# A change to a kernel

A Trainium2 kernel in raw Bass. Each change is traced through the code before it is run; then its result is given, and at the end why.

## The inputs

From the reference program:

~~~python
D_MODEL = 1024
BATCH = 1
SEQ = 256
DEPTH = 1
DEC_BATCH = 8
DEC_SEQ = 4
PAST_LEN = 2048
PAGE_SIZE = 128
D_RNN = D_MODEL
N_GATE_BLOCKS = 8
GATE_BLOCK = D_RNN // N_GATE_BLOCKS
CONV_A_WIDTH = 4
RG_C = 8.0
D_CONF = D_MODEL
CONF_WIDTH = 31
N_EXPERTS = 32
TOP_K = 4
D_EXPERT = D_MODEL
SWIGLU_LIMIT = 7.0
SWIGLU_ALPHA = 1.702
EPS = 1e-6
D_IN = D_RNN + 2 * D_CONF + 2 * D_MODEL
kernel_name = 'hawk_conformer_moe_parallel_step'
_drawn_inputs = setup_inputs
def setup_inputs(seed: int = 0) -> dict:
    key = jax.random.key(seed)
    ks = jax.random.split(key, 40)
    f32 = jnp.float32
    nrm = lambda k, shape, s: jax.random.normal(k, shape, f32) * s
    L = DEPTH
    lam_u = jax.random.uniform(ks[10], (L, D_RNN), f32, minval=0.9, maxval=0.999)
    lam_s = lam_u ** (1.0 / RG_C)
    return {
        'x_prompt': nrm(ks[0], (BATCH, SEQ, D_MODEL), 1.0),
        'x_sample': nrm(ks[1], (DEC_BATCH, DEC_SEQ, D_MODEL), 1.0),
        'state_conv_a': nrm(ks[2], (L, DEC_BATCH, CONV_A_WIDTH - 1, D_RNN), 1.0),
        'state_h': nrm(ks[3], (L, DEC_BATCH, D_RNN), 0.5),
        'state_conf': nrm(ks[4], (L, DEC_BATCH, CONF_WIDTH - 1, D_CONF), 0.5),
        'g_mix': 1.0 + nrm(ks[5], (L, D_MODEL), 0.02),
        'w_in': nrm(ks[6], (L, D_MODEL, D_IN), D_MODEL ** -0.5),
        'w_conv_a': nrm(ks[7], (L, CONV_A_WIDTH, D_RNN), CONV_A_WIDTH ** -0.5),
        'b_conv_a': nrm(ks[8], (L, D_RNN), 0.02),
        'w_rg_a': nrm(ks[9], (L, N_GATE_BLOCKS, GATE_BLOCK, GATE_BLOCK), GATE_BLOCK ** -0.5),
        'b_rg_a': nrm(ks[11], (L, D_RNN), 0.02),
        'w_rg_x': nrm(ks[12], (L, N_GATE_BLOCKS, GATE_BLOCK, GATE_BLOCK), GATE_BLOCK ** -0.5),
        'b_rg_x': nrm(ks[13], (L, D_RNN), 0.02),
        'rg_lambda': jnp.log(lam_s) - jnp.log1p(-lam_s),
        'w_conf_dw': nrm(ks[14], (L, CONF_WIDTH, D_CONF), CONF_WIDTH ** -0.5),
        'b_conf_dw': nrm(ks[15], (L, D_CONF), 0.02),
        'g_conf_ln': 1.0 + nrm(ks[16], (L, D_CONF), 0.02),
        'b_conf_ln': nrm(ks[17], (L, D_CONF), 0.02),
        'w_conf_pw': nrm(ks[18], (L, D_CONF, D_MODEL), D_CONF ** -0.5),
        'b_conf_pw': nrm(ks[19], (L, D_MODEL), 0.02),
        'w_out': nrm(ks[20], (L, D_MODEL, D_MODEL), D_MODEL ** -0.5),
        'g_ffn': 1.0 + nrm(ks[21], (L, D_MODEL), 0.02),
        'w_router': nrm(ks[22], (L, D_MODEL, N_EXPERTS), D_MODEL ** -0.5),
        'b_router': nrm(ks[23], (L, N_EXPERTS), 0.01),
        'w_gate': nrm(ks[24], (L, N_EXPERTS, D_MODEL, D_EXPERT), D_MODEL ** -0.5),
        'b_gate': nrm(ks[25], (L, N_EXPERTS, D_EXPERT), 0.02),
        'w_up': nrm(ks[26], (L, N_EXPERTS, D_MODEL, D_EXPERT), D_MODEL ** -0.5),
        'b_up': nrm(ks[27], (L, N_EXPERTS, D_EXPERT), 0.02),
        'w_down': nrm(ks[28], (L, N_EXPERTS, D_EXPERT, D_MODEL), D_EXPERT ** -0.5),
        'b_down': nrm(ks[29], (L, N_EXPERTS, D_MODEL), 0.02),
        'g_final': 1.0 + nrm(ks[30], (D_MODEL,), 0.02),
    }
def setup_inputs(seed=0):
    import zlib
    import numpy as np
    out = dict(_drawn_inputs(seed))
    spreads = {}
    factors = {'b_rg_a': 12.833,
     'b_conf_ln': 3.131,
     'b_router': 3.109,
     'b_gate': 6.605,
     'b_up': 8.0,
     'b_down': 6.285,
     'g_final': 21.28,
     'b_rg_x': 5.056}
    for name, (base, spread) in spreads.items():
        noise = np.random.default_rng([zlib.crc32(name.encode()), seed]).standard_normal(out[name].shape)
        drawn = base * np.exp(spread * noise) if base else spread * noise
        out[name] = __import__('jax').numpy.asarray(drawn.astype(out[name].dtype))
    for name, factor in factors.items():
        out[name] = (out[name] * factor).astype(out[name].dtype)
    return out
~~~

## The kernel

This version passes the check below. Parts that the changes do not touch are left out, as marked.

~~~python
from contextlib import ExitStack
import numpy as np
import concourse.bass as bass
from concourse import mybir
from concourse.alu_op_type import AluOpType as ALU
ACT = mybir.ActivationFunctionType
F32 = mybir.dt.float32
BF16 = mybir.dt.bfloat16
I32 = mybir.dt.int32
AX_X = mybir.AxisListType.X
P = 128
D = 1024
NT = D // P
T_P = 256
SEQS, STEPS = 8, 4
T_S = SEQS * STEPS
T = T_P + T_S
TILES = 3
T_PAD = TILES * P
KA, KC = 4, 31
HA, HC = KA - 1, KC - 1
E = 32
CAP = 64
# ... lines 24 to 26 left out
W_DW, W_CA, B_CA, B_RA, B_RX, LAM, B_DW, G_LN, B_LN, B_PW = 0, 31, 35, 36, 37, 38, 39, 40, 41, 42
# ... lines 28 to 32 left out
TILE_ORDER = (2, 0, 1)
BK_GU, BK_D, BK_X, BK_SEL, BK_HT, BK_OUT = 0, 2, 3, 4, 5, 6
# ... lines 35 to 56 left out
JOBS = mixer_jobs()
JOB = {name: j for j, (name, _) in enumerate(JOBS)}
def emptied_before(j, who):
    return sum(w == who for _, w in JOBS[:j + 1])
def build(nc, A, O):
    with ExitStack() as ctx:
        def sb(name, shape, dt=F32):
            return ctx.enter_context(nc.sbuf_tensor(name, shape, dt))
        def sem(name):
            return ctx.enter_context(nc.semaphore(name))
        ring = sb("ring", [P, SLOTS, SLOT])
        acc = sb("acc", [P, TILES, D])
        par = sb("par", [P, NT, N_PAR])
        w_rg = sb("w_rg", [P, 2, NT, P])
        w_rt = sb("w_rt", [P, NT, E])
        b_rt = sb("b_rt", [P, E])
        g_mix = sb("g_mix_c", [P, NT])
        g_ffn = sb("g_ffn_c", [P, NT])
# ... lines 75 to 80 stand in the diff
        stat = sb("stat", [P, 8 * TILES])
        lamw = sb("lamw", [P, 6, NT])
        lg = sb("lg", [P, TILES, E + 4])
        lgr = sb("lgr", [P, TILES, E + 4])
        top = sb("top", [P, TILES, 8])
        mask = sb("mask", [P, TILES, E])
        mask_h = sb("mask_h", [P, TILES, E], BF16)
        comb = sb("comb", [P, TILES, E])
        rank = sb("rank", [P, TILES, E])
        rnk2 = sb("rnk2", [P, TILES, E])
        counts = sb("counts", [P, E + 1], I32)
        cntf = sb("cntf", [P, E + 1])
        WS = 21504
        ws = sb("ws", [P, WS])
        at = [0]
        def take(words):
            at[0] += words
            assert at[0] <= WS, at
            return ws[:, at[0] - words:at[0]]
# ... lines 100 to 130 left out
        st_x = ig_w[:, 0:2 * D].rearrange("p (b d) -> p b d", b=2)
        v_new = ig_w[:, 2 * D:2 * D + NT * T_S].rearrange("p (c t) -> p c t", c=NT)
        xa_new = ga_w[:, TW + 2 * D:TW + 2 * D + NT * SEQS * HA].rearrange("p (c t) -> p c t", c=NT)
        silu = [vx_w[:, TW + c * T:TW + (c + 1) * T] for c in range(NT - 1)] + [sg_w[:, T:2 * T]]
        v_sum = xc_w[:, 2 * T_S * KC:2 * T_S * KC + T]
        v_sq = silu[0:NT - 1] + [sg_w[:, 0:T]]
        at[0] = 0
        h_tok = take(TILES * D).rearrange("p (i d) -> p i d", i=TILES)
        h_cm_w = take(NT * T_PAD)
        h_cm = h_cm_w.rearrange("p (k t) -> p k t", k=NT)
# ... lines 141 to 152 stand in the diff
        u_e = take(D)[0:CAP]
        hid = take(D)[0:CAP]
# ... lines 155 to 164 stand in the diff
        def bank(j):
            return ps[:, j % 8, :]
        s_x = [sem(f"x{i}_loaded") for i in range(TILES)]
        s_par = sem("params_loaded")
        s_sta = sem("conv_a_and_h_state_loaded")
        s_stc = sem("conf_state_loaded")
# ... lines 171 to 177 stand in the diff
        s_wrg = sem("gate_blocks_loaded")
        landed = [sem(f"slot{s}_landed") for s in range(SLOTS)]
        used = sem("chunks_used")
        filled = sem("psum_filled")
# ... lines 182 to 184 left out
        s_const = sem("constants_ready")
        s_seed = sem("constant_seeds_ready")
# ... lines 187 to 211 left out
        s_m = sem("merged_ready")
        s_hn = sem("h_normed")
        s_split = sem("h_parts_cast")
        s_rest = sem("h_rest_ready")
# ... lines 216 to 221 left out
        s_pick = sem("gate_up_bias_picks_ready")
        s_pickd = sem("down_bias_picks_ready")
# ... lines 224 to 238 left out
        s_add = sem("output_added")
# ... lines 240 to 278 left out
        def more_pieces(eng, most, piece, before=None, after=None):
# ... lines 280 to 292 left out
        with nc.Block() as block:
            @block.sync
            def _(sp):
                for i in range(2):
                    sp.dma_start(acc[:, i, :], A["x_prompt"][0, i * P:(i + 1) * P, :]).then_inc(s_x[i], 16)
                sp.wait_ge(s_zero, 1)
                sp.dma_start(acc[0:T_S, 2, :], flat(A["x_sample"])).then_inc(s_x[2], 16)
                for n in range(MIX_CHUNKS):
                    if n == 1:
                        sp.dma_start(sta_rows[0:SEQS * HA, :], flat(A["state_conv_a"][0])).then_inc(s_sta, 16)
                        sp.dma_start(sta_rows[SEQS * HA:SEQS * KA, :], A["state_h"][0]).then_inc(s_sta, 16)
                        sp.dma_start(stc_rows[0:SEQS * HC // 2],
                                     flat(A["state_conf"][0]).rearrange("(h p) d -> p h d", h=2)).then_inc(s_stc, 16)
                        sp.wait_ge(s_par, 160)
                    if n == 4:
                        for m, name in enumerate(("w_rg_a", "w_rg_x")):
                            sp.dma_start(w_rg[:, m], A[name][0].rearrange("n c d -> c n d")).then_inc(s_wrg, 16)
                        sp.dma_start(w_rt[:], A["w_router"][0].rearrange("(p k) e -> p k e", k=NT)).then_inc(s_rt, 16)
                        sp.dma_start(b_rt[:], A["b_router"].to_broadcast([P, E])).then_inc(s_rt, 16)
                        sp.dma_start(g_ffn[:], A["g_ffn"][0].rearrange("(p k) -> p k", k=NT)).then_inc(s_rt, 16)
                    if n >= SLOTS:
                        sp.wait_ge(filled, JOB[LAST_FILL[n - SLOTS]] + 1)
                    for h in range(2):
                        if n < 10:
                            c = w_in_cols(n, h)
                            dst = slot_half(n, h).rearrange("p (k n) -> p k n", k=NT)
                            sp.dma_start(dst, w_in[:, :, c:c + 256]).then_inc(landed[n % SLOTS], 16)
                        elif n < 12:
                            k = 4 * (n - 10) + 2 * h
                            dst = slot_half(n, h).rearrange("p (k n) -> p k n", k=2)
                            sp.dma_start(dst, w_pw[:, k:k + 2, :]).then_inc(landed[n % SLOTS], 16)
                        else:
                            dst = slot_half(n, h).rearrange("p (k n) -> p k n", k=4)
                            cols = slice((n - 12) * 512, (n - 11) * 512)
                            sp.dma_start(dst, w_out[:, 4 * h:4 * h + 4, cols]).then_inc(landed[n % SLOTS], 16)
                def load(e, m, slot, kind, q):
                    if type(m) is int and m < SLOTS:
                        sp.wait_ge(filled, JOB[LAST_FILL[MIX_CHUNKS - SLOTS + m]] + 1)
                    else:
                        sp.wait_ge(used, m - SLOTS + 1)
                    for h in range(2):
# ... lines 334 to 338 left out
                        sp.dma_start(dst, src).then_inc(landed[slot], 16)
# ... lines 340 to 343 left out
                sp.wait_ge(filled, JOB["i7"] + 1)
                for k in range(2):
                    sp.dma_start(early_down[k], w_down[EARLY, :, k * D:(k + 1) * D]).then_inc(s_early, 16)
# ... lines 347 to 349 left out
                sp.wait_ge(filled, JOB["ho1"] + 1)
                sp.wait_ge(s_m, NT)
                for h in range(2):
# ... lines 353 to 360 stand in the diff
                load_early(3)
                sp.wait_ge(filled, JOB["logits1"] + 1)
                load_early(2)
                sp.wait_ge(s_split, 3 * TILES)
                for h in range(2):
                    sp.dma_start(spare[:, h * HALF:(h + 1) * HALF],
# ... lines 367 to 386 left out
                more_pieces(sp, most, load_piece, after=lambda: sp.wait_ge(s_fin, 2 * TILES))
                for i in range(TILES):
                    sp.wait_ge(s_fin, i + 1)
                    dst = O[0][0, i * P:(i + 1) * P, :] if i < 2 else flat(O[1])
                    sp.dma_start(dst, h_tok[0:min(P, T - i * P), i, :]).then_inc(s_end, 16)
                sp.wait_ge(s_end, 48)
            @block.gpsimd
            def _(pool):
                pool.memset(ident[:], 0.0).then_inc(s_seed, 1)
                pool.memset(tri[:], 1.0).then_inc(s_seed, 1)
                pool.memset(ones[:], 1.0 / D).then_inc(s_const, 1)
                pool.memset(ones_h[:], 1.0).then_inc(s_const, 1)
                pool.wait_ge(s_seed, 1)
                pool.affine_select(out=ident[:], in_=ident[:], compare_op=ALU.not_equal, fill=1.0, base=0,
                                   pattern=[[-1, P]], channel_multiplier=1).then_inc(s_const, 1)
                pool.wait_ge(s_seed, 2)
                pool.affine_select(out=tri[:], in_=tri[:], compare_op=ALU.is_gt, fill=0.0, base=0,
# ... lines 404 to 409 stand in the diff
                    pool.dma_start(par_rows[r:r + n, :], A[name][0] if n > 1 else A[name]).then_inc(s_par, 16)
                for c in range(0, NT, 2):
# ... lines 412 to 418 left out
                    if c == 0:
                        pool.wait_ge(empt_v, EV("par"))
                        pool.wait_ge(empt_a, EA("stc3"))
                        pool.wait_ge(filled, JOB["sta"] + 1)
                    else:
                        pool.wait_ge(s_conv, (c - 2) * (KC + 2) + CONV_MID)
                    for cc in (c, c + 1):
# ... lines 426 to 428 left out
                        for t in range(STEPS):
                            ins = pool.tensor_tensor(taps_s[:, cc % 2, :, t, :], v[:, :, t:t + KC], w, ALU.mult)
                        ins.then_inc(s_tap, 1)
                pool.dma_start(O[7][0][:, 0:HC - STEPS, :], A["state_conf"][0][:, STEPS:HC, :]).then_inc(s_store, 16)
# ... lines 433 to 447 left out
                for c in range(1, NT):
# ... lines 449 to 452 left out
                    pool.tensor_tensor(v_sum, vc[:, 0, :] if c == 1 else v_sum, vc[:, c, :], ALU.add).then_inc(s_vsum, 1)
                for c in range(1, NT):
                    pool.wait_ge(s_sqv, c + 1)
                    if c > 1:
                        pool.wait_ge(s_vsq, c - 1)
                    pool.tensor_tensor(v_sq[0], v_sq[0], v_sq[c], ALU.add).then_inc(s_vsq, 1)
# ... lines 459 to 474 stand in the diff
            @block.scalar
            def _(act):
                act.dma_start(g_mix[:], A["g_mix"][0].rearrange("(p k) -> p k", k=NT)).then_inc(s_gain, 16)
                act.wait_ge(s_const, 1)
                act.activation(stat[:, 8 * TILES - 1:], ones[:, 0:1], ACT.Sqrt)
                def empty(name):
                    act.wait_ge(filled, JOB[name] + 1)
                    return bank(JOB[name])
                def square(i, dst, sums):
                    act.activation(dst, acc[:, i, :], ACT.Square, accum_out=stat[:, sums + i:sums + i + 1]).then_inc(s_sq, 1)
# ... lines 485 to 495 left out
                for k in range(0, NT, 2):
                    act.activation(hn[:, k, :], empty(f"hn{k}")[:, 0:T], ACT.Copy, scale=g_mix[:, k:k + 1]).then_inc(empt_a, 1)
                for c in range(NT):
                    z = empty(f"va{c}")
                    act.copy(vx[:, c, HC:HC + T_P], z[:, 0:T_P])
                    act.copy(vx[:, c, HC + T_P:].rearrange("p (s t) -> p s t", s=SEQS)[:, :, HC:],
                             z[:, T_P:T].rearrange("p (s t) -> p s t", s=SEQS)).then_inc(empt_a, 1)
# ... lines 503 to 505 left out
                    act.activation(sg[:, c % 2, :], z[:, 0:T], ACT.Sigmoid).then_inc(empt_a, 1)
# ... lines 507 to 515 left out
                for c in range(NT):
                    z = empty(f"xa{c}")
                    act.copy(xa[:, c, HA:HA + T_P], z[:, 0:T_P])
                    act.copy(xa[:, c, HA + T_P:].rearrange("p (s t) -> p s t", s=SEQS)[:, :, HA:],
                             z[:, T_P:T].rearrange("p (s t) -> p s t", s=SEQS)).then_inc(empt_a, 1)
                for c in range(4):
                    act.activation(gate_a[:, c, :], empty(f"ga{c}")[:, 0:T], ACT.Sigmoid).then_inc(empt_a, 1)
                for name, st, b, r in (("vp", st_v, 0, HC), ("vs", st_v, 1, T_S), ("xp", st_x, 0, HA),
                                       ("xs", st_x, 1, SEQS * HA)):
                    for h in range(2):
                        act.copy(st[0:r, b, h * 512:(h + 1) * 512], empty(f"{name}{h}")[0:r, :]).then_inc(empt_a, 1)
                for c in range(4, NT):
                    act.activation(gate_a[:, c, :], empty(f"ga{c}")[:, 0:T], ACT.Sigmoid).then_inc(empt_a, 1)
# ... lines 529 to 532 left out
                for c in range(4):
                    act.activation(gate_b[:, c, :], empty(f"gb{c}")[:, 0:T], ACT.Sigmoid).then_inc(empt_a, 1)
# ... lines 535 to 537 left out
                for c in range(NT):
                    act.activation(silu[c], vc[:, c, :], ACT.Sigmoid, scale=par[:, c, G_LN:G_LN + 1],
                                   bias=par[:, c, B_LN:B_LN + 1]).then_inc(s_sil, 1)
                for c in (4, 5, 6, 7):
                    act.activation(gate_b[:, c, :], empty(f"gb{c}")[:, 0:T], ACT.Sigmoid).then_inc(empt_a, 1)
                for c in range(NT):
                    act.activation(rt[:, c, :], empty(f"r{c}")[:, 0:T], ACT.Sigmoid,
                                   bias=par[:, c, B_RA:B_RA + 1]).then_inc(empt_a, 1)
                    act.activation(ig[:, c, :], empty(f"i{c}")[:, 0:T], ACT.Sigmoid,
                                   bias=par[:, c, B_RX:B_RX + 1]).then_inc(empt_a, 1)
# ... lines 548 to 557 left out
                act.wait_ge(s_m, NT)
                for h in range(2):
                    act.copy(st_h[0:1 + SEQS, h * 512:(h + 1) * 512], empty(f"ho{h}")[0:1 + SEQS, :]).then_inc(empt_a, 1)
                for n, i in enumerate(TILE_ORDER):
                    act.wait_ge(empt_v, EV(f"out{i}1" if i < 2 else "out2"))
                    square(i, h_tok[:, i, :], 12)
                    root(i, TILES + n + 1, 15)
                    act.wait_ge(s_hn, n + 1)
# ... lines 566 to 572 stand in the diff
                def turned(k, b):
                    act.wait_ge(s_htp, k + 1)
                    act.copy(hid_t[:, b, :, :], ps[:, BK_HT, :].rearrange("p (k s) -> p k s", k=NT)).then_inc(s_hts, 1)
# ... lines 576 to 580 left out
                def selection(g):
                    act.wait_ge(s_stp, g + 1)
                    act.copy(sel_t, ps[:, BK_SEL, 0:T_PAD]).then_inc(s_sts, 1)
                def output(k, d, last_chunk, bk=BK_D):
# ... lines 585 to 588 left out
                    for h in range(2):
                        ins = act.copy(y_e[d * CAP:(d + 1) * CAP, h * 512:(h + 1) * 512], ps[h * CAP:(h + 1) * CAP, bk, :])
                    ins.then_inc(s_y, 1)
                sigmoid(0)
# ... lines 593 to 598 stand in the diff
                        selection(pair - 1)
                    turned(e - 1, 1 - b)
                    sigmoid(e)
# ... lines 602 to 618 left out
                for i in range(TILES):
                    act.wait_ge(s_add, TILES * (E // 2 - 1) + i + 1)
# ... lines 621 to 631 left out
            def _(pe):
                def fill(name):
                    j = JOB[name]
# ... lines 635 to 637 left out
                        if emptied_before(j - 8, "v"):
                            pe.wait_ge(empt_v, emptied_before(j - 8, "v"))
                    return bank(j)
# ... lines 641 to 647 stand in the diff
                    for i in range(TILES):
                        n = min(P, T - i * P)
                        ins = turn(z[:, i * P:i * P + n], x_tok[0:n, i, k::NT])
                    ins.then_inc(filled, 1)
                def w_in_job(name, n, h, i):
                    w = slot_half(n, h).rearrange("p (k n) -> p k n", k=NT)
                    z = fill(name)
                    for k in range(NT):
                        ins = nc.tensor.matmul(z[:, 0:T], w[:, k, i * P:(i + 1) * P], hn[:, k, :],
                                               start=(k == 0), stop=(k == NT - 1))
                    ins.then_inc(filled, 1)
                def turn_rows():
# ... lines 660 to 663 left out
                    ins.then_inc(filled, 1)
# ... lines 665 to 668 left out
                    ins.then_inc(filled, 1)
                    pe.wait_ge(s_stc, 16)
                    rows = SEQS * HC // 2
                    for i in range(4):
# ... lines 673 to 677 left out
                        ins.then_inc(filled, 1)
# ... lines 679 to 696 left out
                for name, r, src in (("vp", HC, lambda c: vx[:, c, T_P:T_P + HC]),
# ... lines 698 to 700 left out
                    for h in range(2):
# ... lines 702 to 704 left out
                        ins.then_inc(filled, 1)
# ... lines 706 to 708 left out
                nc.tensor.matmul(fill("mean")[:, 0:T], ones[:], v_sum, start=True, stop=True).then_inc(filled, 1)
# ... lines 710 to 712 left out
                nc.tensor.matmul(z[:, 0:T], ones[:], v_sq[0], start=True, stop=True).then_inc(filled, 1)
# ... lines 714 to 716 left out
                for c in range(NT):
                    for m, name in enumerate(("r", "i")):
                        z = fill(f"{name}{c}")
                        nc.tensor.matmul(z[:, 0:T], w_rg[:, m, c, :], xc[:, c, :], start=True, stop=True).then_inc(filled, 1)
# ... lines 721 to 724 left out
                for c in range(NT):
# ... lines 726 to 729 left out
                    ins.then_inc(filled, 1)
                pe.wait_ge(s_hs, 1)
                for h in range(2):
# ... lines 733 to 735 left out
                    ins.then_inc(filled, 1)
# ... lines 737 to 740 left out
                pe.wait_ge(s_m, NT)
                def out_rows(i, halves=(0, 1)):
                    for h in halves:
# ... lines 744 to 747 left out
                        ins.then_inc(filled, 1)
# ... lines 749 to 751 left out
                def turn_h(i, warm=0):
                    keep_warm(fill(f"ht{i}a"), warm)
                    pe.wait_ge(s_hn, TILE_ORDER.index(i) + 1)
                    for h in range(2):
# ... lines 756 to 758 left out
                        ins.then_inc(filled, 1)
                def logits(i, warm=0):
# ... lines 761 to 768 left out
                    ins.then_inc(filled, 1)
# ... lines 770 to 775 left out
                ins.then_inc(filled, 1)
# ... lines 777 to 794 left out
                ins.then_inc(filled, 1)
                def gather(k, b):
                    pe.wait_ge(s_sel, k + 1)
# ... lines 798 to 809 stand in the diff
                    if not (type(k) is int and k < 2):
                        pe.wait_ge(s_gc, k)
# ... lines 812 to 819 stand in the diff
                        for h in range(2):
                            for m in range(2):
                                ins = nc.tensor.matmul(ps[m * CAP:(m + 1) * CAP, bk + h, :], x_e[:, b, 2 * q + t, :],
# ... lines 823 to 825 left out
                def gate_up_chunk(b, q, slot, fill, bk=BK_GU, last=None):
                    pe.wait_ge(landed[slot], fill)
                    gate_up_rows(b, q, ring[:, slot, :], q == 3 if last is None else last, bk).then_inc(used, 1)
# ... lines 829 to 848 left out
                def turn_hidden(k):
                    for t in range(NT):
                        ins = turn(ps[:, BK_HT, t * CAP:(t + 1) * CAP], hid[:, t::NT])
                    ins.then_inc(s_htp, 1)
                def down_bias(k, b, bk=BK_D):
                    pe.wait_ge(s_hts, k + 1)
                    pe.wait_ge(s_pickd, k + 1)
                    if not (type(k) is int and k == 0):
                        if bk == BK_D:
                            pe.wait_ge(s_y, k)
# ... lines 859 to 866 stand in the diff
                            ins = nc.tensor.matmul(ps[h * CAP:(h + 1) * CAP, bk, :], hid_t[:, b, k, :],
                                                   w[:, h * 512:(h + 1) * 512], start=False, stop=(k == NT - 1))
                    return ins
                def down_chunk(b, q, slot, fill, bk=BK_D):
                    pe.wait_ge(landed[slot], fill)
                    down_rows(b, 4 * q, [ring[:, slot, t * D:(t + 1) * D] for t in range(4)], bk).then_inc(used, 1)
                def down(k, b, slots, fills):
# ... lines 874 to 876 left out
                def spread_tile(k, g, i, rows=P, bk=None):
                    if i == 0:
                        pe.wait_ge(s_y, k + 1)
                        pe.wait_ge(s_sts, g + 1)
                    if bk is None:
# ... lines 882 to 890 stand in the diff
                def fills_from(m0, n, e=0):
                    return [landed_by(m0 + q, e) for q in range(n)]
                assert JOB["rank"] % 8 != BK_X
# ... lines 894 to 901 stand in the diff
                slots, fills = slots_from(0, 7), fills_from(0, 7)
                gate_up_bias(0, 0)
                pe.wait_ge(s_xe, 1)
# ... lines 905 to 907 left out
                gate_up_bias(1, 1, BK_OUT)
                pe.wait_ge(s_xe, 2)
                gate_up_chunk(1, 0, slots[3], fills[3], BK_OUT)
                pe.wait_ge(s_first, 32)
                gate_up_rows(0, 0, first_gu, True).then_inc(s_gu0, 1)
                for q in range(1, 4):
                    gate_up_chunk(1, q, slots[3 + q], fills[3 + q], BK_OUT)
# ... lines 915 to 920 stand in the diff
                        return slots_from(chunk(e, 0), n), fills_from(chunk(e, 0), n)
                    first = 2 if chunk is gu_chunk else 1
                    return slots_from(chunk(first, 0), n), fills_from(chunk(first, 0), n, since)
# ... lines 924 to 961 left out
                pe.wait_ge(s_add, TILES * (E // 2 - 1))
# ... lines 963 to 965 left out
                def piece(e, n, r):
                    k, g = E + n, E // 2 + n
                    pe.wait_ge(s_add, TILES * g)
# ... lines 969 to 978 left out
            def _(dve):
                steps = [0]
                def link(ins):
                    steps[0] += 1
                    ins.then_inc(ord_v, 1)
                    dve.wait_ge(ord_v, steps[0])
                def full(name):
                    dve.wait_ge(filled, JOB[name] + 1)
                    return bank(JOB[name])
                V = nc.vector
                V.memset(acc[:, 2, :], 0.0).then_inc(s_zero, 1)
# ... lines 990 to 992 left out
                def mean_square(i, n, sums):
                    m = sums + 3 + i
                    dve.wait_ge(s_sq, n)
                    V.tensor_scalar(stat[:, m:m + 1], stat[:, m - 3:m - 2], 1.0 / D, EPS, ALU.mult, ALU.add).then_inc(s_ms, 1)
# ... lines 997 to 1004 left out
                for i in range(TILES):
                    inv = inverse_root(i, i + 1, 0)
# ... lines 1007 to 1031 left out
                def convolve(c, taps, hist, src, dst, w_row, b_row, done):
# ... lines 1033 to 1035 left out
                    for j in range(taps):
                        for n in range(4):
# ... lines 1038 to 1045 left out
                            else:
                                dve.wait_ge(done, base + (4 * (j - 1) + n + 1))
                                V.scalar_tensor_tensor(y, x, w, y, ALU.mult, ALU.add).then_inc(done, 1)
                with dve.Fori(0, NT // 2) as half:
# ... lines 1050 to 1052 left out
                    for j in range(KC):
                        past = 0
                        if j == KC // 2:
                            dve.wait_ge(s_tap, c + 2)
                            for n in range(2):
                                V.tensor_reduce(vc[:, c + n, T_P:].rearrange("p (s t) -> p s t", s=SEQS),
                                                taps_s[:, n], AX_X, ALU.add).then_inc(s_conv, 1)
                            for n in range(2):
                                dve.wait_ge(s_conv, base + (CONV_MID - 3 + n))
                                V.tensor_scalar(vc[:, c + n, T_P:], vc[:, c + n, T_P:], par[:, c + n, B_DW:B_DW + 1], None,
                                                ALU.add).then_inc(s_conv, 1)
# ... lines 1064 to 1066 left out
                        for n in range(2):
                            w = par[:, c + n, W_DW + j:W_DW + j + 1]
                            x, y = vx[:, c + n, j:j + T_P], vc[:, c + n, 0:T_P]
                            if j == 0:
                                V.tensor_scalar(y, x, w, par[:, c + n, B_DW:B_DW + 1], ALU.mult, ALU.add).then_inc(s_conv, 1)
                            else:
                                dve.wait_ge(s_conv, base + (2 * (j - 1) + n + 1 + (past if j != KC // 2 else 0)))
                                V.scalar_tensor_tensor(y, x, w, y, ALU.mult, ALU.add).then_inc(s_conv, 1)
# ... lines 1075 to 1078 left out
                V.tensor_tensor(vc[:, :, :], vc[:, :, :], mean, ALU.subtract).then_inc(empt_v, 1)
# ... lines 1080 to 1083 left out
                V.tensor_scalar(sg[:, 0, :], full("var")[:, 0:T], EPS, None, ALU.add).then_inc(empt_v, 1)
                dve.wait_ge(s_root, TILES + 1)
                link(V.reciprocal(sg[:, 0, :], sg[:, 1, :]))
                inv = sg[:, 0, :].unsqueeze(1).to_broadcast([P, NT, T])
                V.tensor_tensor(vc[:, :, :], vc[:, :, :], inv, ALU.mult).then_inc(s_ln, 1)
# ... lines 1089 to 1098 left out
                V.scalar_tensor_tensor(xc[:, :, :], aa[:, :, :], 1.0, rt[:, :, :], ALU.add, ALU.mult).then_inc(s_w, 1)
# ... lines 1100 to 1109 left out
                V.tensor_tensor_scan(xc_w, xa_w[:, 0:TW], ig_w, 0.0, ALU.mult, ALU.add).then_inc(s_hs, 1)
                dve.wait_ge(s_hs, 1)
                link(V.tensor_tensor(gate_a[:, :, :], gate_a[:, :, :], xc[:, :, :], ALU.mult))
                for c in range(NT):
                    V.scalar_tensor_tensor(mt[:, c, :], full(f"pw{c}")[:, 0:T], par[:, c, B_PW:B_PW + 1], gate_b[:, c, :],
                                           ALU.add, ALU.mult).then_inc(empt_v, 1)
                    dve.wait_ge(empt_v, EV(f"pw{c}"))
                    V.tensor_tensor(mt[:, c, :], mt[:, c, :], gate_a[:, c, :], ALU.add).then_inc(s_m, 1)
                gain = g_ffn[:, :].unsqueeze(2).to_broadcast([P, NT, P])
                def complete(i, halves=(0, 1)):
                    if i == 2:
                        z = full("out2")
                        for c in range(4):
                            a = acc[0:T_S, 2, c * 256:(c + 1) * 256]
                            ins = V.tensor_tensor(a, z[c * T_S:(c + 1) * T_S, 0:256], a, ALU.add)
                        ins.then_inc(empt_v, 1)
                        return
                    for h in halves:
                        a = acc[:, i, h * 512:(h + 1) * 512]
# ... lines 1129 to 1135 stand in the diff
                        V.tensor_tensor(h_cm[:, 4 * h:4 * h + 4, i * P:(i + 1) * P], z, gain[:, 4 * h:4 * h + 4, :],
                                        ALU.mult).then_inc(empt_v, 1)
                def choose(i):
                    V.tensor_tensor(lg[:, i, 0:E], full(f"logits{i}")[:, 0:E], b_rt[:], ALU.add).then_inc(empt_v, 1)
                    dve.wait_ge(empt_v, EV(f"logits{i}"))
                    link(V.max(top[:, i, :], lg[:, i, :]))
                    V.tensor_scalar(stat[:, i:i + 1], top[:, i, 0:1], -1.0, None, ALU.mult).then_inc(s_neg, 1)
                    dve.wait_ge(s_neg, TILE_ORDER.index(i) + 1)
                    link(V.memset(top[:, i, 4:8], -3.0e38))
                    link(V.match_replace(lgr[:, i, :], top[:, i, :], lg[:, i, :], 3.0e38))
# ... lines 1146 to 1163 left out
                take_turned(1)
                choose(1)
                z = full("rank")
# ... lines 1167 to 1180 stand in the diff
                    for i in range(TILES):
# ... lines 1182 to 1188 stand in the diff
                    z = ps[:, BK_X, :].rearrange("p (k s) -> p k s", k=NT)
                    V.tensor_tensor(x_e[:, b, :, :], z, gains, ALU.mult).then_inc(s_xe, 1)
                def pair_ps(m, k):
                    bk = BK_OUT if type(k) is int and k == 1 else BK_GU
                    return ps[m * CAP:(m + 1) * CAP, bk:bk + 2, :].rearrange("p h n -> p (h n)")
# ... lines 1194 to 1202 left out
                def hidden(k):
                    dve.wait_ge(s_uc, k + 1)
                    dve.wait_ge(s_gc, k + 1)
                    if not (type(k) is int and k == 0):
                        dve.wait_ge(s_htp, k)
                    V.scalar_tensor_tensor(hid, u_e, 1.0, g_e, ALU.add, ALU.mult).then_inc(s_prod, 1)
                    dve.wait_ge(s_prod, k + 1)
                    dve.wait_ge(s_sig, k + 1)
                    V.tensor_tensor(hid, hid, sig_e, ALU.mult).then_inc(s_hid, 1)
                def add_tile(g, i, bk=BK_OUT):
# ... lines 1213 to 1220 stand in the diff
                select(0, 0, rank)
                select(1, 1, rank)
                z = full("rank")
                link(V.tensor_copy(cntf[:, 0:E], z[:, TILES * E:(TILES + 1) * E]))
                link(V.tensor_reduce(cntf[:, E:E + 1], cntf[:, 0:E], AX_X, ALU.max))
                V.tensor_copy(counts[:, :], cntf[:, :]).then_inc(s_cnt, 1)
                V.tensor_copy(rnk2[:, :, :], rank[:, :, :]).then_inc(empt_v, 1)
                dve.wait_ge(empt_v, EV("rank"))
                take_inputs(0, 0)
                dve.wait_ge(s_exp, TILES)
                link(V.tensor_tensor(comb[:, :, :], comb[:, :, :], mask[:, :, :], ALU.mult))
                link(V.tensor_reduce(stat[:, 3:6], comb[:, :, :], AX_X, ALU.add))
                link(V.tensor_scalar(stat[:, 3:6], stat[:, 3:6], 1.0e-30, None, ALU.max))
# ... lines 1234 to 1270 left out
                def next_ranks(r):
                    dve.wait_ge(s_cnt, r)
                    V.tensor_scalar(rnk2[:, :, :], rnk2[:, :, :], -float(CAP), None, ALU.add).then_inc(s_cnt, 1)
                def piece(e, n, r):
                    k = E + n
                    dve.wait_ge(s_cnt, r + 1)
                    select(e, 0, rnk2)
                    take_inputs(k, 0)
                    clamp_gate(k, N_CHUNKS + 6 * n + 3)
                    clamp_up(k)
                    hidden(k)
                    select_weighted(e, 0, E // 2 + n, rnk2)
                    add_output(E // 2 + n)
                def norm_rows(i, n):
                    V.scalar_tensor_tensor(h_tok[:, i, :], acc[:, i, :], inverse(i, n, 0), g_fin, ALU.mult,
                                           ALU.mult).then_inc(s_fin, 1)
                def norm_again():
                    dve.wait_ge(s_fin, TILES)
                    V.memset(stat[:, 12:13], 0.0).then_inc(s_sum, 1)
# ... lines 1290 to 1317 left out
~~~

## The check

Each version is built for the chip and then run in the instruction-level simulator with its race detector on. The run must end, and the outputs must be finite and agree with the reference within bounds. A version can fail by a data race, a semaphore race, a deadlock, NaN or inf, wrong values, a read of memory that it has not written, or a refusal by the build. The simulator fills memory that was never written with NaN and refuses most reads of bytes that still belong to an earlier tile. The race detector takes semaphore waits and drains, with what follows from them, as order. Queue order serves between TensorE's matmuls and transposes, except in the row-tile case below; on another engine it does not order a compute instruction's write after an earlier compute instruction's read, whatever the distance. It also counts as data races, when nothing orders them, two engines on one PSUM bank and 32-partition quadrant, reads included; two matmuls from different row tiles of one tiling mode into one bank and quadrant; and two Pool instructions in which different Q7 cores both read or both write the same 16 partitions, the cores being counted from each operand's start partition. A wait on an engine's compute instruction covers its earlier compute instructions. Most reads of SBUF or PSUM bytes last written under another tensor's name are refused, padding included.

## Change 1, to the kernel above

~~~diff
--- before.py
+++ after.py
@@ -75,6 +75,7 @@
         ident = sb("ident", [P, P])
         ones = sb("ones", [P, P])
         slot_no = sb("slot_no", [P, CAP])
+        bias_rows = sb("bias_rows", [P, E], BF16)
         tri = sb("tri", [P, P], BF16)
         ones_h = sb("ones_h", [P, P], BF16)
         h0 = sb("h0", [P, NT, SEQS])
@@ -141,12 +142,16 @@
         spare = ws[:, 0:SLOT]
         g_fin = ws[:, SLOT:SLOT + D]
         w_rg_w = w_rg[:].rearrange("p m c n -> p (m c n)")
-        h_split = take(3 * TILES * D // 2).bitcast(BF16).rearrange("p (s i d) -> p s i d", s=3, i=TILES)
-        x_e = take(2 * NT * CAP).rearrange("p (b k s) -> p b k s", b=2, k=NT)
+        h_split = take(3 * 2 * D // 2).bitcast(BF16).rearrange("p (s i d) -> p s i d", s=3, i=2)
+        h_rows = take(D // 2).bitcast(BF16)
+        x_e_w = take(2 * NT * CAP)
+        x_e = x_e_w.rearrange("p (b k s) -> p b k s", b=2, k=NT)
         hid_t_w = take(2 * NT * CAP)
         hid_t = hid_t_w.rearrange("p (b k s) -> p b k s", b=2, k=NT)
         st_h = hid_t_w[:, 0:D]
         y_e = take(D)
+        bias = take(3 * D // 2).bitcast(BF16).rearrange("p (m d) -> p m d", m=3)
+        raw_bias = [y_e, x_e_w, y_e]
         first_gu = ws[:, at[0]:at[0] + SLOT]
         g_e = take(D)[0:CAP]
         sig_e = take(D)[0:CAP]
@@ -155,10 +160,8 @@
         sel = take(2 * TILES * CAP // 2).bitcast(BF16).rearrange("p (b i s) -> p b i s", b=2, i=TILES)
         sel_w = take(TILES * 2 * CAP).rearrange("p (i d s) -> p i d s", i=TILES, d=2)
         sel_t = take(T_PAD)
-        pick = take(2 * 3 * CAP).rearrange("p (b m s) -> p b m s", b=2, m=3)
+        pick = take(2 * 2 * CAP // 2).bitcast(BF16).rearrange("p (b m s) -> p b m s", b=2, m=2)
         spare_row = take(D)
-        at[0] = max(at[0], WS - D)
-        bias = take(D)
         early_down = [w_rg_w[:, 0:D], w_rg_w[:, D:2 * D], ws[:, SLOT + D:SLOT + 2 * D], spare_row]
         early_down += [spare[:, k * D:(k + 1) * D] for k in range(4)]
         ps = ctx.enter_context(nc.psum_tensor("ps", [P, 8, 512], F32))
@@ -171,7 +174,8 @@
         s_gain = sem("g_mix_loaded")
         s_rt = sem("router_and_g_ffn_loaded")
         s_bias = sem("bias_loaded")
-        s_bz = sem("rows_without_bias_cleared")
+        s_part = sem("bias_parts_steps")
+        s_btab = sem("bias_tables_ready")
         s_gfin = sem("g_final_loaded")
         s_early = sem("early_down_rows_loaded")
         s_first = sem("first_chunk_loaded")
@@ -353,8 +357,6 @@
                     sp.dma_start(first_gu[:, h * HALF:(h + 1) * HALF], (w_gate, w_up)[h][0, :, 0:HALF]).then_inc(s_first, 16)
                 load_gu(1, 1)
                 sp.wait_ge(filled, JOB["out11"] + 1)
-                for m, name in enumerate(("b_gate", "b_up", "b_down")):
-                    sp.dma_start(bias[m * E:(m + 1) * E, :], A[name][0]).then_inc(s_bias, 16)
                 load_gu(1, 2)
                 def load_early(k):
                     sp.dma_start(early_down[k], w_down[EARLY, :, k * D:(k + 1) * D]).then_inc(s_early, 16)
@@ -404,6 +406,10 @@
                                    pattern=[[1, P]], channel_multiplier=-1).then_inc(s_const, 1)
                 pool.iota(slot_no[:], [[1, CAP]], base=0, channel_multiplier=0,
                           allow_small_or_imprecise_dtypes=True).then_inc(s_const, 1)
+                pool.wait_ge(s_const, 5)
+                pool.tensor_tensor(cntf[:, 0:E], ident[:, 0:E], ident[:, E:2 * E], ALU.add).then_inc(s_seed, 1)
+                pool.wait_ge(s_seed, 3)
+                pool.tensor_tensor(bias_rows[:], cntf[:, 0:E], ident[:, 2 * E:3 * E], ALU.add).then_inc(s_const, 1)
                 for name, r, n in (("w_conf_dw", W_DW, KC), ("w_conv_a", W_CA, KA), ("b_conv_a", B_CA, 1),
                                    ("b_rg_a", B_RA, 1), ("b_rg_x", B_RX, 1), ("rg_lambda", LAM, 1), ("b_conf_dw", B_DW, 1),
                                    ("g_conf_ln", G_LN, 1), ("b_conf_ln", B_LN, 1), ("b_conf_pw", B_PW, 1)):
@@ -459,16 +465,44 @@
                 pool.wait_ge(empt_a, EA("ho1"))
                 pool.dma_start(O[3][0], st_h[0:1, :]).then_inc(s_store, 16)
                 pool.dma_start(O[6][0], st_h[1:1 + SEQS, :]).then_inc(s_store, 16)
-                for n, i in enumerate(TILE_ORDER):
-                    if n == 2:
-                        pool.wait_ge(filled, JOB["out11"] + 1)
-                        pool.wait_ge(s_rest, 4)
-                        pool.memset(bias[3 * E:, :], 0.0).then_inc(s_bz, 1)
-                        pool.wait_ge(s_bz, 1)
+                def load_bias(m):
+                    for r in range(3):
+                        pool.dma_start(raw_bias[m][r * E:(r + 1) * E, :],
+                                       A[("b_gate", "b_up", "b_down")[m]][0]).then_inc(s_bias, 16)
+                def split_bias(m):
+                    pool.wait_ge(s_bias, 48 * (m + 1))
+                    for s in range(3):
+                        n = (3 - s) * E
+                        ins = pool.tensor_copy(bias[0:n, m, :], raw_bias[m][0:n, :])
+                        if s == 2:
+                            ins.then_inc(s_btab, 1)
+                            break
+                        ins.then_inc(s_part, 1)
+                        pool.wait_ge(s_part, 4 * m + 2 * s + 1)
+                        n -= E
+                        pool.tensor_tensor(raw_bias[m][0:n, :], raw_bias[m][0:n, :], bias[0:n, m, :],
+                                           ALU.subtract).then_inc(s_part, 1)
+                        pool.wait_ge(s_part, 4 * m + 2 * s + 2)
+                def rest(n, i):
                     pool.wait_ge(filled, JOB[f"ht{i}b"] + 1)
                     for s in range(2):
                         pool.wait_ge(s_split, 3 * n + s + 1)
-                        pool.tensor_tensor(h_tok[:, i, :], h_tok[:, i, :], h_split[:, s, i, :], ALU.subtract).then_inc(s_rest, 1)
+                        rows = P if i < 2 else (2 - s) * T_S
+                        part = h_split[:, s, i, :] if i < 2 else h_rows[0:rows, :]
+                        h = h_tok[0:rows, i, :]
+                        pool.tensor_tensor(h, h, part, ALU.subtract).then_inc(s_rest, 1)
+                pool.wait_ge(s_m, NT)
+                load_bias(0)
+                load_bias(1)
+                pool.memset(bias[3 * E:, :, :], 0.0)
+                pool.memset(h_rows[3 * T_S:, :], 0.0)
+                split_bias(0)
+                load_bias(2)
+                rest(0, TILE_ORDER[0])
+                split_bias(1)
+                rest(1, TILE_ORDER[1])
+                rest(2, TILE_ORDER[2])
+                split_bias(2)
                 pool.wait_ge(filled, JOB["logits1"] + 1)
                 pool.dma_start(g_fin, A["g_final"].rearrange("(a d) -> a d", a=1).to_broadcast([P, D])).then_inc(s_gfin, 16)
                 pool.wait_ge(s_store, N_STORES)
@@ -566,7 +600,9 @@
                     for s in range(3):
                         if s:
                             act.wait_ge(s_rest, 2 * n + s)
-                        act.copy(h_split[:, s, i, :], h_tok[:, i, :]).then_inc(s_split, 1)
+                        rows = P if i < 2 else (3 - s) * T_S
+                        part = h_split[:, s, i, :] if i < 2 else h_rows[0:rows, :]
+                        act.copy(part, h_tok[0:rows, i, :]).then_inc(s_split, 1)
                 for n, i in enumerate(TILE_ORDER):
                     act.wait_ge(s_neg, n + 1)
                     act.activation(comb[:, i, :], lg[:, i, 0:E], ACT.Exp, bias=stat[:, i:i + 1]).then_inc(s_exp, 1)
@@ -593,6 +629,7 @@
                 act.wait_ge(s_store, N_STORES)
                 turned(0, 0)
                 sigmoid(1)
+                act.wait_ge(s_btab, 3)
                 output(0, 0, d_chunk(0, 1))
                 def expert(e, b, pair):
                     if b == 0:
@@ -641,7 +678,7 @@
                 def turn(dst, src):
                     k = src.shape[0]
                     return nc.tensor.transpose(dst, src, ident[0:k, 0:k])
-                pe.wait_ge(s_const, 5)
+                pe.wait_ge(s_const, 6)
                 pe.wait_ge(s_xn, TILES)
                 for k in range(NT):
                     z = fill(f"hn{k}")
@@ -798,12 +835,12 @@
                     if not (type(k) is int and k == 0):
                         pe.wait_ge(s_xe, k)
                     for t in range(NT):
-                        n = 0
+                        z = ps[:, BK_X, t * CAP:(t + 1) * CAP]
                         for s in range(3):
-                            for i in range(TILES):
-                                ins = nc.tensor.matmul(ps[:, BK_X, t * CAP:(t + 1) * CAP], h_split[:, s, i, t::NT],
-                                                       sel[:, b, i, :], start=(n == 0), stop=(n == 3 * TILES - 1))
-                                n += 1
+                            for i in range(2):
+                                nc.tensor.matmul(z, h_split[:, s, i, t::NT], sel[:, b, i, :],
+                                                 start=(s == 0 and i == 0), stop=False)
+                        ins = nc.tensor.matmul(z, h_rows[:, t::NT], sel[:, b, 2, :], start=False, stop=True)
                     ins.then_inc(s_xg, 1)
                 def gate_up_bias(k, b, bk=BK_GU):
                     pe.wait_ge(s_pick, k + 1)
@@ -812,8 +849,8 @@
                         pe.wait_ge(s_uc, k)
                     for h in range(2):
                         for m in range(2):
-                            nc.tensor.matmul(ps[m * CAP:(m + 1) * CAP, bk + h, :], pick[:, b, m, :],
-                                             bias[:, h * 512:(h + 1) * 512], start=True, stop=False)
+                            nc.tensor.matmul(ps[m * CAP:(m + 1) * CAP, bk + h, :], pick[:, b, 0, :],
+                                             bias[:, m, h * 512:(h + 1) * 512], start=True, stop=False)
                 def gate_up_rows(b, q, w, last=False, bk=BK_GU):
                     w = w.rearrange("p (m k n) -> p m k n", m=2, k=2)
                     for t in range(2):
@@ -859,8 +896,8 @@
                         else:
                             pe.wait_ge(s_xe, k + 1)
                     for h in range(2):
-                        nc.tensor.matmul(ps[h * CAP:(h + 1) * CAP, bk, :], pick[:, b, 2, :],
-                                         bias[:, h * 512:(h + 1) * 512], start=True, stop=False)
+                        nc.tensor.matmul(ps[h * CAP:(h + 1) * CAP, bk, :], pick[:, b, 1, :],
+                                         bias[:, 2, h * 512:(h + 1) * 512], start=True, stop=False)
                 def down_rows(b, k0, rows, bk=BK_D):
                     for k, w in enumerate(rows, k0):
                         for h in range(2):
@@ -882,9 +919,14 @@
                         bk = BK_OUT
                         if not (type(g) is int and g == 0 and i == 0):
                             pe.wait_ge(s_add, TILES * g + i)
-                    for h in range(2):
-                        ins = nc.tensor.matmul(ps[:, bk + h, :], sel_t[0:rows, i * P:(i + 1) * P],
-                                               y_e[0:rows, h * 512:(h + 1) * 512], start=True, stop=True)
+                    if i < 2:
+                        for h in range(2):
+                            ins = nc.tensor.matmul(ps[:, bk + h, :], sel_t[0:rows, i * P:(i + 1) * P],
+                                                   y_e[0:rows, h * 512:(h + 1) * 512], start=True, stop=True)
+                    else:
+                        for c in range(4):
+                            ins = nc.tensor.matmul(ps[c * T_S:(c + 1) * T_S, bk, 0:256], sel_t[0:rows, 2 * P:T],
+                                                   y_e[0:rows, c * 256:(c + 1) * 256], start=True, stop=True)
                     ins.then_inc(s_sc, 1)
                 def slots_from(m0, n):
                     return [slot_of(m0 + q) for q in range(n)]
@@ -894,8 +936,7 @@
                 pe.wait_ge(empt_v, EV("logits1"))
                 keep_warm(ps[:, BK_X, :], 6)
                 pe.wait_ge(s_split, 3 * TILES)
-                pe.wait_ge(s_bz, 1)
-                pe.wait_ge(s_bias, 48)
+                pe.wait_ge(s_btab, 2)
                 gather(0, 0)
                 pe.wait_ge(empt_v, EV("rank"))
                 keep_warm(ps[:, BK_GU, :], 4)
@@ -915,6 +956,7 @@
                 hidden_ready(0)
                 turn_hidden(0)
                 gather(2, 0)
+                pe.wait_ge(s_btab, 3)
                 down(0, 0, slots_from(d_chunk(0, 0), 2), fills_from(d_chunk(0, 0), 2))
                 def ring_place(chunk, e, n, since):
                     if type(e) is int:
@@ -1129,7 +1171,12 @@
                         V.tensor_tensor(a, full(f"out{i}{h}"), a, ALU.add).then_inc(empt_v, 1)
                 def norm(i):
                     inv = inverse_root(i, TILES + TILE_ORDER.index(i) + 1, 12)
-                    V.tensor_scalar(h_tok[:, i, :], acc[:, i, :], inv, None, ALU.mult).then_inc(s_hn, 1)
+                    ins = V.tensor_scalar(h_tok[:, i, :], acc[:, i, :], inv, None, ALU.mult)
+                    if i == 2:
+                        link(ins)
+                        for r in range(1, 3):
+                            ins = V.tensor_copy(h_tok[r * T_S:(r + 1) * T_S, 2, :], h_tok[0:T_S, 2, :])
+                    ins.then_inc(s_hn, 1)
                 def take_turned(i):
                     for h in range(2):
                         z = full(f"ht{i}{'ab'[h]}")[:, :].rearrange("p (k t) -> p k t", k=4)
@@ -1167,14 +1214,14 @@
                 zr = z[:, 0:TILES * E].rearrange("p (i e) -> p i e", i=TILES)
                 link(V.scalar_tensor_tensor(rank[:, :, :], zr, 1.0, mask[:, :, :], ALU.add, ALU.mult))
                 link(V.tensor_scalar(rank[:, :, :], rank[:, :, :], -1.0, None, ALU.add))
-                picks = ident[:, :].rearrange("p (m e) -> p m e", e=E)
+                for r in range(1, 3):
+                    ins = V.tensor_copy(rank[r * T_S:(r + 1) * T_S, 2, :], rank[0:T_S, 2, :])
+                link(ins)
                 def select(e, b, ranks):
                     for i in range(TILES):
                         ins = V.tensor_scalar(sel[:, b, i, :], slot_no[:, :], ranks[:, i, bass.ds(e, 1)], None, ALU.is_equal)
                     ins.then_inc(s_sel, 1)
-                    for m in range(2):
-                        ins = V.tensor_copy(pick[:, b, m, :], picks[:, m, bass.ds(e, 1)].to_broadcast([P, CAP]))
-                    ins.then_inc(s_pick, 1)
+                    V.tensor_copy(pick[:, b, 0, :], bias_rows[:, bass.ds(e, 1)].to_broadcast([P, CAP])).then_inc(s_pick, 1)
                 def select_weighted(e, d, g, ranks):
                     if d == 0 and not (type(g) is int and g == 0):
                         dve.wait_ge(s_stp, g)
@@ -1182,7 +1229,7 @@
                         ins = V.tensor_scalar(sel_w[:, i, d, :], slot_no[:, :], ranks[:, i, bass.ds(e, 1)],
                                               comb[:, i, bass.ds(e, 1)], ALU.is_equal, ALU.mult)
                     ins.then_inc(s_selw, 1)
-                    V.tensor_copy(pick[:, d, 2, :], picks[:, 2, bass.ds(e, 1)].to_broadcast([P, CAP])).then_inc(s_pickd, 1)
+                    V.tensor_copy(pick[:, d, 1, :], bias_rows[:, bass.ds(e, 1)].to_broadcast([P, CAP])).then_inc(s_pickd, 1)
                 gains = g_ffn[:, :].unsqueeze(2).to_broadcast([P, NT, CAP])
                 def take_inputs(k, b):
                     dve.wait_ge(s_xg, k + 1)
@@ -1213,8 +1260,14 @@
                     dve.wait_ge(s_sc, TILES * g + (i + 1))
                     if not (type(g) is int and g == 0):
                         dve.wait_ge(s_add, TILES * g + (i - TILES + 1))
-                    V.tensor_tensor(acc[:, i, :], ps[:, bk:bk + 2, :].rearrange("p h n -> p (h n)"),
-                                    acc[:, i, :], ALU.add).then_inc(s_add, 1)
+                    if i < 2:
+                        ins = V.tensor_tensor(acc[:, i, :], ps[:, bk:bk + 2, :].rearrange("p h n -> p (h n)"),
+                                              acc[:, i, :], ALU.add)
+                    else:
+                        for c in range(4):
+                            a = acc[0:T_S, 2, c * 256:(c + 1) * 256]
+                            ins = V.tensor_tensor(a, ps[c * T_S:(c + 1) * T_S, bk, 0:256], a, ALU.add)
+                    ins.then_inc(s_add, 1)
                 def add_output(g):
                     for i in range(TILES):
                         add_tile(g, i)
~~~

### Trace

1. The diff, in order.
- `bias_rows` [128,32] bf16 is new.
- The workspace is re-laid: `h_split` has 2 tiles, and `h_rows`, `x_e_w` and a bf16 `bias` (3 tables) are added. `raw_bias = [y_e, x_e_w, y_e]`, and `pick` is bf16.
- `s_bz` goes; `s_part` and `s_btab` come.
- The SP bias loads go.
- Pool builds `bias_rows` through `cntf` (`s_seed` 3, `s_const` 6).
- Pool gets `load_bias`, `split_bias` and `rest`.
- ACT casts tile 2 into `h_rows` and waits `s_btab` 3.
- PE waits `s_const` 6; gather, the bias matmuls and `spread_tile` change, with waits on `s_btab` 2 and 3.
- DVE replicates rows of `h_tok` and `rank`, picks from `bias_rows`, and adds tile 2 in four quadrants.

2. Space in words: `h_tok` 0–3072, `h_cm` to 6144, `h_split` to 9216, `h_rows` to 9728, `x_e` to 10752, `hid_t` to 11776, `y_e` to 12800, `bias` to 14336. Four D takes end at 18432; `sel` 192, `sel_w` 384, `sel_t` 384, `pick` 128 and `spare_row` 1024 end at 20544. That is below 21504, so it fits. `bias_rows` adds 64 bytes per partition.

3. Does the constant build read finished data? `s_const` receives `ones`, `ones_h`, `ident`, `tri` and `slot_no`, which makes 5, and Pool waits for 5. `cntf` is then written with `s_seed` 3 and waited for before the second add. Row p below 96 holds a one at column p mod 32; rows 96–127 are zero. PE waits `s_const` 6 before its first `filled`, so the later DVE reads of `bias_rows` and the rewrite of `cntf` follow. Closed.

4. Is the split arithmetic right? For m=0, rows 0:96 are cast, rows 0:64 have the cast subtracted, rows 0:64 are cast, rows 0:32 are subtracted, and rows 0:32 are cast. Rows 64–95 hold the high part, 32–63 the middle and 0–31 the low. `s_part` is met at 1, 2, 3, 4; for m=1 at 5 to 8. The picks sum the three rows, and rows 96 and up are cleared by `pool.memset(bias[3 * E:, :, :], 0.0)`. The values are right provided that the raw rows have landed.

5. Have they landed? `load_bias(m)` issues three DMAs, each `.then_inc(s_bias, 16)`. The order is `load_bias(0)`, `load_bias(1)`, two memsets, `split_bias(0)`. No wait stands between the two loads, so six DMAs worth 96 increments are in flight on one semaphore. `split_bias(0)` waits `s_bias >= 48 * (0 + 1) = 48`. Can increments of the second load meet it? The Trainium skill's DMA page, on why a DMA increments by 16, says that two DMAs in flight sharing one semaphore let a wait pass before the earlier one has fully landed, because the later one's engines fill the count. It also says that DMAs on one queue are not ordered. For example, 40 increments from load 0 and 8 from load 1 make 48 while part of `y_e` is still unwritten. The wait can be met by different increments. The suspicion stands, on straight-line code executed once.

6. Does anything else order load 0 before load 1? The memsets touch `bias` and `h_rows`, not the raw buffers, and carry no wait. `pool.wait_ge(s_m, NT)` comes before both loads. Nothing does. In `split_bias(1)` the wait is for 96. `load_bias(2)` has been issued by then, so up to 144 are possible while 96 is awaited: the same fault again, with nothing forcing load 1's last increments before load 2's. Only the wait for 144 is unambiguous.

7. `load_bias(2)` overwrites `y_e`. The last instruction of `split_bias(0)` is the s=2 copy reading `raw_bias[0][0:32]`; it does `ins.then_inc(s_btab, 1)` and then `break`. No Pool wait on `s_btab` follows, and the next instruction is the DMA into `y_e[0:32, :]`. The queue does not order this DMA's write after that copy's earlier read, so this is a data race too. It comes after the wait of step 5.

8. Tile 2's parts. DVE normalises `h_tok[:,2]`, links, then copies rows 0:32 to 32:64 and 64:96; `s_hn` is on the last copy. ACT casts 96, 64 and 32 rows into `h_rows`; Pool subtracts over 64 and 32 rows. `s_split` 1, 2 and `s_rest` 1, 2 alternate, so each overwrite of `h_rows` waits for Pool's read. Rows 96 and up of `h_rows` are cleared by Pool before `rest(0, 2)`. The `s_rest` of that tile reaches ACT, and PE waits `s_split` 9, which follows. Closed.

9. `rank` rows 32:96 of tile 2 repeat rows 0:32 and are linked before `select`. Gather's `h_rows` matmul thus sums three parts against equal selections. Whether the mask removes rows past 32 lies in omitted lines. `sel_w` rows past 32 reach only `sel_t` columns beyond `2 * P:T`, which tile 2 no longer reads.

10. `spread_tile` for i=2 writes `ps[c*32:(c+1)*32, bk, 0:256]` with 32 stationary columns: four column tiles and one row tile. DVE reads each quadrant into `acc[0:32]` after `s_sc`. Each add has one PSUM input, which is legal. The `s_add` counts are unchanged. Closed.

11. Uses of the raw buffers. `take_inputs(0, 0)` writes `x_e` only after `s_xg`, and PE had waited `s_btab` 2. ACT's first `output` into `y_e` waits `s_btab` 3. Closed. Whether mixer buffers under 11776–14336 are dead at `s_m` = 8 depends on omitted lines 100–130. The old `st_h` occupied 11776–12800 with the same wait, which covers the new `y_e`.

12. Deadlock: Pool waits for DMAs it issued itself, then for `ht2b`, and PE reaches that job without needing `s_btab`. No cycle is seen.

13. Ranking. Step 5's wait for 48 with 96 increments outstanding is present on every schedule and is reached first on the Pool queue. The similar wait for 96 and the unordered DMA over `y_e` come later. The forecast is a refusal for a semaphore race, with the data race of step 7 as the alternative.

Verdict before the run: it fails with a semaphore race (chance of passing: 5 in 100).

### Result

The version failed with a semaphore race.

~~~text
SemaphoreRace: Pool (I-545) waits for semaphore $108 bias_loaded >= 48, which can be met by Pool (I-536) (incremented it to 16), Pool (I-537) (incremented it to 32), Pool (I-538) (incremented it to 48) and also by Pool (I-539) (incremented it to 64), Pool (I-540) (incremented it to 80), Pool (I-541) (incremented it to 96): on hardware the wait may pass after either.
~~~

## Trying a fix

Step 5 found it: I-536 to I-538 are `load_bias(0)`, I-539 to I-541 `load_bias(1)`, and I-545 waits for 48 of their 96 on `bias_loaded`. Each table needs its own semaphore, which also mends step 6's wait for 96; step 7's overwrite of `y_e` needs `s_btab` 1.

~~~diff
--- before.py
+++ after.py
@@ -174,5 +174,5 @@
         s_gain = sem("g_mix_loaded")
         s_rt = sem("router_and_g_ffn_loaded")
-        s_bias = sem("bias_loaded")
+        s_bias = [sem(f"bias{m}_loaded") for m in range(3)]
         s_part = sem("bias_parts_steps")
         s_btab = sem("bias_tables_ready")
@@ -469,7 +469,7 @@
                     for r in range(3):
                         pool.dma_start(raw_bias[m][r * E:(r + 1) * E, :],
-                                       A[("b_gate", "b_up", "b_down")[m]][0]).then_inc(s_bias, 16)
+                                       A[("b_gate", "b_up", "b_down")[m]][0]).then_inc(s_bias[m], 16)
                 def split_bias(m):
-                    pool.wait_ge(s_bias, 48 * (m + 1))
+                    pool.wait_ge(s_bias[m], 48)
                     for s in range(3):
                         n = (3 - s) * E
@@ -498,4 +498,5 @@
                 pool.memset(h_rows[3 * T_S:, :], 0.0)
                 split_bias(0)
+                pool.wait_ge(s_btab, 1)
                 load_bias(2)
                 rest(0, TILE_ORDER[0])
~~~

Each wait for 48 now counts all three increments of 16 that its semaphore ever gets, so no other load can meet it. The wait on `s_btab` 1 follows the copy that supplies it, so it cannot deadlock, and it holds the DMA over `y_e` behind that read. The net cost is two semaphores. The remaining risk is a hidden fault: buffers in left-out lines may still be live where the raw rows land. Chance of passing: 77 in 100.

The patched version passed the check.

The pass confirms that separate semaphores and the added wait clear the check; the patched version was not run on a chip. The patch cures the fault and keeps both early loads in flight. It gives up only the issue of `load_bias(2)` ahead of the completion of the last copy of `split_bias(0)`. No run tested the `s_btab` wait alone. The forecast's remaining risk was a guess at left-out lines; the pass met no fault there.

## Why change 1 failed

An increment that a wait did not count is safe when it is ordered after the wait, or after the increments that the wait counted. The second load's increments are ordered after neither. The Trainium skill's page "DMA: Bandwidth & Descriptors" gives the reason: a DMA's engines finish independently.

Before the change, PE waited for 48 on `s_bias`, the total of its three loads.

The result on a chip could be wrong too: that page records stale reads on trn2 from this pattern, so the Pool copy could cast rows that had not arrived. This kernel was not run on a chip.

The trace in hindsight. The forecast was right, and step 5 decided it. Step 6 correctly extends the fault to the wait for 96; the message does not reach that wait.

Step 7 named a second fault, the DMA into `y_e[0:32, :]` behind a Pool copy that nothing waited for. The failing run never reported it. The patched version does not have it, because `pool.wait_ge(s_btab, 1)` now precedes `load_bias(2)`, but no run showed that race by itself.

Steps 9 and 11 rested partly on left-out lines, and step 11's open range leaves out `x_e_w`, the other raw buffer, at 9728 to 10752. The failing run does not settle these; the simulator pass of the patched version met no fault there.

To carry over. When a change issues several groups of DMAs on one semaphore and nothing orders one group after another, compare each wait's value with the total that all groups not ordered after the wait may add. A wait below that total does not prove that a particular group has landed. Wait for the total, issue a later group only after a wait that proves the earlier one, or give each group its own semaphore.
